# Two-layer attention, mLSTM and pooling step with product-key expert layers

A Trainium2 kernel in Tile, and a series of changes to it. Each change is traced through the code, then its result is given.

Each of two layers first runs `mixing`, which projects 384 normalised tokens, runs attention, mLSTM and pooling, and adds the gated result to `X`; the float32 products in `project`, `project_T`, `up` and `down` are made of three passes over high and low halves. It then scores product keys and applies the selected experts in two ways. For the 256 tokens of the second stream, `dense` walks all 64 pairs of expert blocks: `up` runs 18 pairs ahead, `build` prepares the weights of the next group, and `weigh` and `down` accumulate into `po`. For the 128 prompt tokens, the generator `prompt_experts` gathers expert rows by index, up to 128 per step, and `dense` spreads its steps over the pairs, accumulating into `pp`. Tile supplies semaphores and slots; `behind` (`tc.keep_in_program_order`) and `tc.issue_after` fix some orders by hand.

## The inputs

The reference program's inputs, by name, type and shape:

~~~text
x_prompt: float32 [1, 128, 1024]
x_sample: float32 [1, 256, 1024]
cache_k: float32 [1, 2, 128, 2, 64]
cache_v: float32 [1, 2, 128, 2, 64]
state_C: float32 [1, 2, 2, 4, 64, 64]
state_n: float32 [1, 2, 2, 4, 64]
state_m: float32 [1, 2, 2, 4]
c: float32 [1, 1024]
c_ctx: float32 [1024]
w_mod: float32 [2, 1024, 6144]
b_mod: float32 [2, 6144]
norm1_g: float32 [2, 1024]
norm2_g: float32 [2, 1024]
w_in: float32 [2, 1024, 2064]
gate_b: float32 [2, 16]
attn_sink: float32 [2, 8]
mlstm_norm_g: float32 [2, 256]
pool_w: float32 [2, 4, 64, 64]
pool_scale: float32 [2, 256]
w_out: float32 [2, 1024, 1024]
peer_wq: float32 [2, 1024, 2048]
peer_keys: float32 [2, 8, 2, 128, 128]
peer_u: float32 [2, 16384, 1024]
peer_v: float32 [2, 16384, 1024]
final_norm_g: float32 [1024]
~~~

## The kernel

This version passes the check below. Parts that the changes do not touch are left out, as marked.

~~~python
from contextlib import ExitStack, contextmanager
import numpy as np
import concourse.bass as bass
import concourse.tile as tile
from concourse import mybir
from concourse._compat import with_exitstack
F32 = mybir.dt.float32
F16 = mybir.dt.float16
BF16 = mybir.dt.bfloat16
F32R = mybir.dt.float32r
I32 = mybir.dt.int32
U32 = mybir.dt.uint32
AF = mybir.ActivationFunctionType
ALU = mybir.AluOpType
AX = mybir.AxisListType
PSUM = bass.MemoryType.PSUM
P = 128
D = 1024
KC = 8
DEPTH = 2
NEXP = 16384
NEG = -1.0e30
EPS = 1e-6
HH = (0, 2, 1, 3)
T = 3 * P
TC = 16
GROUPS = ((0, 28), (28, 52), (52, 80), (80, 104), (104, 128))
GMAX = (28, 24)
NP = 64
NCH = 2 * P // TC
PSM = (dict(at=3, m=1, pm=1, pj=3), dict(at=3, m=2, pj=3))
NRAW = 4
LAG = 3
END = 7
HEAD = 36.0
EARLY = 8.0
LOOK = 18
GS = 16384.0
@with_exitstack
def tile_hybrid_step(ctx: ExitStack, tc: tile.TileContext, I, O):
    nc = tc.nc
    ve, ac, pe, gp, sy = nc.vector, nc.scalar, nc.tensor, nc.gpsimd, nc.sync
    cst = ctx.enter_context(tc.tile_pool(name="cst", bufs=1))
    ring = ctx.enter_context(tc.tile_pool(name="ring", bufs=1))
    sm = ctx.enter_context(tc.tile_pool(name="sm", bufs=1))
    dram = ctx.enter_context(tc.tile_pool(name="dram", bufs=1, space=bass.MemoryType.DRAM))
    def phase(name, side="left"):
        return tc.tile_pool(name=name, bufs=1, side=side, reuse_waits="tile")
    BANKS = {}
    @contextmanager
    def banks(name, **tags):
        with tc.tile_pool(name=name, bufs=1, space=PSUM, reuse_waits="tile") as pool:
            for tag, n in tags.items():
                BANKS[tag] = (pool, n)
            yield
            for tag in tags:
                del BANKS[tag]
    def bank(tag, name):
        pool, n = BANKS[tag]
        return pool.tile([P, 512], F32, tag=tag, bufs=n, name=name)
    def ld(name, shape, src, pool, tag=None, bufs=None):
        t = pool.tile(shape, F32, name=name, tag=tag or name, bufs=bufs)
        sy.dma_start(t, src)
        return t
    PASSES = ((0, 0), (0, 1), (1, 0))
    def split_into(hi, lo, src, eng=None):
        ac.copy(hi, src)
        return (eng or ve).tensor_sub(lo, src, hi.bitcast(F32))
    def load_split(src, name, eng=None):
        raw = ring.tile([P, 1024], F32, tag="raw", bufs=NRAW, name=f"{name}_r")
        sy.dma_start(raw, src)
        hi = ring.tile([P, 1024], F32R, tag="hi", bufs=3, name=f"{name}_h")
        lo = ring.tile([P, 1024], F32R, tag="lo", bufs=3, name=f"{name}_l")
        last = split_into(hi, lo, raw, eng)
        return hi, lo, last
    def mm3(out, a, b, first, last):
        for n, (x, y) in enumerate(PASSES):
            pe.matmul(out, a[x], b[y], start=first and n == 0, stop=last and n == 2, skip_group_check=True)
    behind = tc.keep_in_program_order
    ident = ld("ident", [P, P], I["c_ident"], cst)
    identb = cst.tile([P, P], BF16, name="identb")
    ve.tensor_copy(identb, ident)
    dmask = ld("dmask", [8, 2], I["c_dmask"], cst)
    iotaT = cst.tile([P, P, TC], F16, name="iotaT")
    iota16 = cst.tile([P, 16, 16], F16, name="iota16")
# ... lines 86 to 89 left out
    Z = [cst.tile([P, 4, 64], F32, name=f"Z{i}") for i in range(2)]
    for z in Z:
        gp.memset(z, 0.0)
    X = []
    xd = [dram.tile([3, P, D], F32, name=f"xd{l}") for l in range(DEPTH)]
    def load_x(pool, src, name):
        X[:] = [pool.tile([P, D], F32, tag="x", bufs=3, name=f"x{name}{i}") for i in range(3)]
        for i in range(3):
            sy.dma_start(X[i], src(i))
    condT = ld("condT", [P, KC, 2], I["condT"], cst)
    silu = cst.tile([P, KC, 32], F32, name="silu")
    ve.memset(silu, 0.0)
    ce = cst.tile([P, KC, 2], F32, name="ce")
# ... lines 103 to 106 left out
    def tsl(i):
        return slice(i * P, (i + 1) * P)
    def rsqrt(ms, n, name):
        v = sm.tile([P, 8], F32, name=f"rv_{name}", tag="rs_v", bufs=2)[:, :n]
        ve.tensor_scalar_add(v, ms, EPS)
        r = sm.tile([P, 8], F32, name=f"rr_{name}", tag="rs_r", bufs=3)[:, :n]
        t = sm.tile([P, 8], F32, name=f"rt_{name}", tag="rs_t", bufs=2)[:, :n]
# ... lines 114 to 122 left out
    def rms_scaled(pool, x, name):
        xn = pool.tile([P, D], F32, tag="r4", bufs=4, name=f"xn_{name}")
        ms = sm.tile([P, 1], F32, tag="ms", bufs=2, name=f"ms_{name}")
# ... lines 126 to 130 left out
    def normed_T(pool, dst, A, B, name, tag, natural=None):
        xns = [rms_scaled(pool, x, f"{name}{i}") for i, x in enumerate(X)]
        for k0 in range(0, KC, 2):
            raw = pool.tile([P, 2, T], F32, tag="r4", bufs=4, name=f"raw_{name}{k0}")
# ... lines 135 to 143 left out
            if natural is not None:
# ... lines 145 to 147 left out
                ac.copy(natural[:, k0 * P:(k0 + 2) * P], pt[:, 0:2 * P])
    def project(src, lhs, name, done):
        pj = [bank("pj", f"pj_{name}{i}") for i in range(3)]
        for u in range(4):
            w = load_split(src[u], f"w_{name}{u}", gp)
            for k in range(2):
                for i in range(3):
                    mm3(pj[i], lhs(2 * u + k, i), [t[:, k * 512:(k + 1) * 512] for t in w[:2]], u == 0 and k == 0,
                        u == 3 and k == 1)
        for i in range(3):
            done(i, pj[i])
    def project_T(src, rhs, name, done, blocks, tag):
        for b in blocks:
            pj = bank(tag, f"pj_{name}{b}")
            w = load_split(src[b], f"w_{name}{b}", gp)
            for k in range(KC):
                mm3(pj[:, 0:T], [t[:, tsl(k)] for t in w[:2]], rhs(k), k == 0, k == KC - 1)
            done(b, pj)
    MOD = [dict() for _ in range(DEPTH)]
    def modulation(l, parts, p1):
        m = MOD[l]
        if not m:
            m["bm"] = ld(f"bm{l}", [12, 512], I["b_mod"][l], cst, tag="bm", bufs=1)
            m["sel"] = ld(f"sel{l}", [12, 12, 32], I["c_sel12"], cst, tag="sel", bufs=1)
            m["nT"] = ld(f"nT{l}", [P, 2, KC], I["nT"][l], cst, tag="nT", bufs=2)
            m["T"] = cst.tile([P, 3, 4, 4, 2], F32, tag="modT", name=f"modT{l}", bufs=2)
            m["rows"] = {}
        for i in parts:
            pm = bank("pm", f"pm{l}{i}")
            for kc in range(KC):
                for hf in range(2):
                    w = ring.tile([P, 1024], F32, tag="raw", bufs=NRAW, name=f"wm{l}{i}{kc}{hf}")
                    sy.dma_start(w, I["w_mod"][l, tsl(kc), i * 2048 + hf * 1024:i * 2048 + (hf + 1) * 1024])
                    for jj in range(2):
                        j = 2 * hf + jj
                        pe.matmul(pm[32 * j:32 * j + 32, :], silu[:, kc, :], w[:, jj * 512:(jj + 1) * 512],
                                  start=(kc == 0), stop=False, skip_group_check=True)
            for j in range(4):
                pe.matmul(pm[32 * j:32 * j + 32, :], m["sel"][:, 4 * i + j, :], m["bm"], start=False, stop=True,
                          skip_group_check=True)
            row = p1.tile([P, 512], F32, tag="modr", name=f"mod{l}{i}")
            ac.copy(row, pm)
            if i > 0:
                m["rows"][i] = dram.tile([4, 32, 512], F32, name=f"modd{l}{i}")
                sy.dma_start(m["rows"][i].rearrange("a b c -> (a b) c"), row)
            pt = bank("pm", f"pmt{l}{i}")
            for q in range(4):
                pe.transpose(pt[:, tsl(q)], row[:, tsl(q)], ident)
            ve.tensor_copy(m["T"][:, i], pt.rearrange("p (q j c) -> p q j c", q=4, j=4)[:, :, :, 0:2])
            n = {0: 0, 2: 1}.get(i)
            if n is None:
                continue
            (ish, jsh), (isc, jsc) = (((0, 0), (0, 2)), ((1, 2), (2, 0)))[n]
            A = cst.tile([P, 2, KC], F32, tag=f"A{n}", bufs=2, name=f"A{l}{n}")
            B = cst.tile([P, 2, KC], F32, tag=f"B{n}", bufs=2, name=f"B{l}{n}")
            for c in range(2):
                for jj in range(2):
                    sl = slice(jj * 4, jj * 4 + 4)
                    ve.scalar_tensor_tensor(A[:, c, sl], m["T"][:, isc, :, jsc + jj, c], 1.0, m["nT"][:, n, sl],
                                            op0=ALU.add, op1=ALU.mult)
                    ve.tensor_copy(B[:, c, sl], m["T"][:, ish, :, jsh + jj, c])
            m[n] = (A, B)
    def gate_row(pool, l, which, cond, tag="r4", n=4):
        i, j0 = ((1, 0), (2, 2))[which]
        g = pool.tile([P, D], F32, tag=tag, bufs=n, name=f"g_{l}{which}{cond}")
        for jj in range(2):
            sy.dma_start(g[:, jj * 512:(jj + 1) * 512],
                         MOD[l]["rows"][i][j0 + jj, cond:cond + 1, :].to_broadcast([P, 512]))
        return g
    def residual(pool, i, py, g, h, name):
        sl = slice(h * 512, (h + 1) * 512)
        t = pool.tile([P, 512], F32, tag="r2", bufs=2, name=f"rs_{name}")
        ve.tensor_mul(t, py, g[:, sl])
        ve.tensor_add(X[i][:, sl], X[i][:, sl], t)
    def mixing(l, p1):
        msk_f = ld(f"msk{l}", [P, 2, P], I["c_mask"], p1, tag="r4", bufs=4)
        mskb = p1.tile([P, 2, P], BF16, name=f"mskb{l}", tag="mskb")
        ve.tensor_copy(mskb, msk_f)
# ... lines 226 to 230 left out
        ones = p1.tile([8, 2 * P], F32, tag="ones", name=f"ones{l}")
# ... lines 232 to 240 left out
        kaT = [p1.tile([P, P], F32, tag="kaT0", name=f"kaT{l}p"), p1.tile([P, 3 * P], F32, tag="kaT1", name=f"kaT{l}s")]
        sy.dma_start(kaT[1][:, 2 * P:3 * P], I["ckT"][l])
        hT = [p1.tile([P, KC, T], F32R, tag=f"hT{z}", name=f"h1T{l}{z}") for z in range(2)]
# ... lines 244 to 246 left out
        nat = [p1.tile([P, 1540], F32, tag="nat", bufs=3, name=f"nat{l}{i}") for i in range(3)]
# ... lines 248 to 252 left out
        qkT = p1.tile([P, 4, T], F32, tag="qkT", name=f"qkT{l}")
        qaT = p1.tile([P, 4, T], F32, tag="qaT", name=f"qaT{l}")
        def rope_apply(dst, src, i, nh, name):
            C = rope[:, i, 0, :]
# ... lines 257 to 259 left out
            t = p1.tile([P, 512], F32, tag="r2", bufs=2, name=f"rt_{name}")[:, :nh * 64]
# ... lines 261 to 268 left out
        rows = {}
        def got_T(b, pj):
            if b == 4:
                rows[1] = gates(1, 2, pj)
# ... lines 273 to 275 left out
        def gates(s, nt, pg):
            n = f"{s}{l}"
            L = nt * P
            c0 = 0 if s == 0 else P
            def row(name, own=False):
                return p1.tile([8, L], F32, tag=f"gr_{name}" + (str(s) if own else ""), name=f"{name}{n}")
# ... lines 282 to 289 left out
            on = ones[:, :L]
            def both(dst, data, init, op):
                ve.tensor_tensor_scan(t1, on, data, init, op0=ALU.mult, op1=op)
                ve.tensor_tensor_scan(t2[:, ::-1], on, data[:, ::-1], init, op0=ALU.mult, op1=op)
# ... lines 294 to 298 left out
            M = row("M", True)
# ... lines 300 to 308 left out
            for i in range(nt):
                pt = bank("m", f"gc{n}{i}")
                pe.transpose(pt[:, 0:8], t1[:, tsl(i)], ident[0:8, 0:8])
                col = p1.tile([P, 16], F32, tag="gcol", bufs=3, name=f"col{n}{i}")
# ... lines 313 to 318 left out
            if s == 0:
                ml = p1.tile([8, 1], F32, tag="mlast", name=f"ml{n}")
# ... lines 321 to 323 left out
            return a, nM, cols
        def got(grp):
            def f(i, pj):
                if grp == 0:
                    if i == 0:
                        ac.copy(q[i], pj)
                    else:
                        rope_apply(q[i], pj, i - 1, 8, f"q{l}{i}")
                    pt = bank("at", f"qT{l}{i}")
                    for j in range(4):
                        pe.transpose(pt[:, tsl(j)], q[i][:, tsl(j)], ident)
                    ac.copy(qaT[:, :, tsl(i)], pt.rearrange("p (j t) -> p j t", j=4))
                elif grp == 1:
                    if i == 0:
                        ac.copy(kv[i], pj[:, 0:256])
                        sy.dma_start(O["kv"][l], kv[i])
                    else:
                        rope_apply(kv[i][:, 0:128], pj[:, 0:128], i - 1, 2, f"k{l}{i}")
                        ac.copy(kv[i][:, 128:256], pj[:, 128:256])
                    gp.memset(vx[i][:, :, 64:65], 1.0)
                    ac.copy(vx[i][:, :, 0:64], pj[:, 256:512].rearrange("p (h d) -> p h d", h=4))
                    pk = bank("at", f"kT{l}{i}")
                    pe.transpose(pk[:, 0:P], kv[i][:, 0:P], ident)
                    ac.copy(kaT[0] if i == 0 else kaT[1][:, tsl(i - 1)], pk[:, 0:P])
                else:
                    ac.activation(og[i], pj[:, 0:256], AF.Exp, scale=-1.0)
                    ac.copy(xp[i], pj[:, 256:512])
                    ve.tensor_scalar_add(og[i], og[i], 1.0)
                    ve.reciprocal(og[i], og[i])
            return f
        project_T(I["w_int"][l], rhs, f"t{l}", got_T, (4, 0, 1, 2, 3), "pj")
        for grp in (1, 0):
            project(I["w_in"][l, grp], lhs, f"i{grp}{l}", got(grp))
        mixT = [[p1.tile([P, 4, T], F32R, tag=f"mixT{z}", name=f"mixT{l}{z}") for z in range(2)]]
        def mix_out(k0, k1, c, src):
            m = mixT[k0 // 4]
            k0, k1 = k0 % 4, k0 % 4 + k1 - k0
            split_into(m[0][:, k0:k1, c], m[1][:, k0:k1, c], src)
        def mlstm_w(s):
            n = f"{s}{l}"
            nt = 2 if s else 1
            t00 = 1 if s else 0
            L = nt * P
            a, nM, _ = rows[s]
            ls = slice(t00 * P, t00 * P + L)
            W, Wk, dls = {}, [], []
            Wall = p1.tile([P, 6 if s else 2, 4, P], F32, tag="W", name=f"W{n}")
            for st in range(nt):
                sc = slice(st * P, (st + 1) * P)
                KQ = p1.tile([P, 2, 2, L], F32, tag="r4", bufs=4, name=f"KQs{n}{st}")
                for half in range(2):
                    b = bank("m", f"KQ{n}{st}{half}")
                    hs = slice(half * 64, half * 64 + 64)
                    for blk in range(2):
                        pe.matmul(b[:, blk * L:(blk + 1) * L], qkT[hs, 2 + blk, tsl(t00 + st)], qkT[hs, blk, ls],
                                  start=True, stop=True)
                    ac.copy(KQ[:, half], b[:, :2 * L].rearrange("p (b t) -> p b t", b=2))
                for d in range(2):
                    for tt in range(nt):
                        if (d == 0 and st > tt) or (d == 1 and st < tt):
                            continue
                        b = bank("m", f"arg{n}{st}{d}{tt}")
                        pe.matmul(b, a[:, sc], e8[:, d * 4:d * 4 + 4, :], start=True, stop=False, skip_group_check=True)
                        for h in range(4):
                            pe.matmul(b[:, tsl(h)], e8[:, d * 4 + h, :], nM[:, tsl(tt)], start=False, stop=(st != tt),
                                      skip_group_check=True)
                        if st == tt:
                            pe.matmul(b, identb, mskb[:, 1 - d, :].unsqueeze(1).to_broadcast([P, 4, P]), start=False,
                                      stop=True, skip_group_check=True)
                        w = Wall[:, len(Wk)]
                        Wk.append((st, d, tt))
                        ac.activation(w, b.rearrange("p (h t) -> p h t", h=4), AF.Exp)
                        if s == 0:
                            dl = p1.tile([P, 4], F32, tag=f"dl{d}", name=f"dl{n}{d}")
                            ve.tensor_copy(dl, w[:, :, P - 1 if d == 0 else 0])
                            dls.append(dl)
                        ve.tensor_mul(w, w, KQ.rearrange("p h b t -> p (h b) t")[:, :, tsl(tt)])
                        W[st, d, tt] = w
            return W, dls
        def mlstm_out(s, W, dls):
            n = f"{s}{l}"
# ... lines 405 to 407 left out
            for tt in range(nt):
                i = t00 + tt
                num = p1.tile([P, 2, 2, 2, 65], F32, tag="mnum", name=f"num{n}{tt}")
                col = cols[tt]
                for half in range(2):
                    if s:
                        pq = bank("m", f"iq{n}{tt}{half}")
                        hs = slice(half * 64, half * 64 + 64)
                        for blk in range(2):
                            pe.matmul(pq[:, blk * 130:(blk + 1) * 130], qkT[hs, blk, tsl(i)], C0[hs, blk, :, :],
                                      start=True, stop=True)
                        e1 = col[:, 8:16].rearrange("p (d h b) -> p h b d", d=2, h=2)[:, half]
                        ve.tensor_mul(num[:, half], pq[:, 0:260].rearrange("p (b d e) -> p b d e", b=2, d=2),
                                      e1.unsqueeze(3).to_broadcast([P, 2, 2, 65]))
                    pi = bank("m", f"in{n}{tt}{half}")
                    pv = pi[:, 0:260].rearrange("p (b d e) -> p b d e", b=2, d=2)
                    for blk in range(2):
                        for d in range(2):
                            sts = [st for st in range(nt) if (st, d, tt) in W]
                            for st in sts:
                                hh = half * 2 + blk
                                pe.matmul(pv[:, blk, d, :], W[st, d, tt][:, hh, :], vx[t00 + st][:, hh, :],
                                          start=(st == sts[0]), stop=(st == sts[-1]), skip_group_check=True)
                    if s:
                        ve.tensor_add(num[:, half], num[:, half], pv)
                    else:
                        ac.copy(num[:, half], pv)
                den = p1.tile([P, 8], F32, tag="mden", name=f"den{n}{tt}")
                en = col[:, 0:8].rearrange("p (d h b) -> p h b d", d=2, h=2)
                dv = den.rearrange("p (h b d) -> p h b d", h=2, b=2)
                for half in range(2):
                    nq = num[:, half, :, :, 64]
                    ve.scalar_tensor_tensor(dv[:, half], nq, -1.0, nq, op0=ALU.mult, op1=ALU.max)
                    ve.tensor_max(dv[:, half], dv[:, half], en[:, half])
                ve.reciprocal(den, den)
                hr = p1.tile([P, 8, 64], F32, tag="mhr", name=f"hr{n}{tt}")
# ... lines 444 to 446 left out
                hm = p1.tile([P, 4, 64], F32, tag="mhm", name=f"hm{n}{tt}")
# ... lines 448 to 450 left out
                ms = p1.tile([P, 4], F32, tag="mms", name=f"mms{n}{tt}")
# ... lines 452 to 462 left out
            if s == 0:
# ... lines 464 to 466 left out
                kn = p1.tile([P, 2, 2, 64], F32, tag="r1", bufs=2, name=f"kn{n}")
                ac.copy(kn, pk[:, 0:256].rearrange("p (b h e) -> p h b e", b=2, h=2))
                for d in range(2):
                    wkk = p1.tile([P, 4, 64], F32, tag="r1", bufs=2, name=f"wk{n}{d}")
# ... lines 471 to 475 left out
                    co = p1.tile([64, 260], F32, tag="r1", bufs=2, name=f"co{n}{d}")
                    ac.copy(co, pc[0:64, 0:260])
                    sy.dma_start(O["st_C"][l, :, d], co)
        def attention(i, tag):
            n = f"{i}{l}"
            ka = kaT[0] if i == 0 else kaT[1]
            vs = [kv[0][:, P:2 * P]] if i == 0 else [kv[1][:, P:2 * P], kv[2][:, P:2 * P], cv]
            nkp = len(vs)
            nk = nkp * P
            po = bank(tag, f"oT{n}")
            nh = 2 if i else 4
            for g in range(2):
                gs = slice(g * 64, g * 64 + 64)
                for j0 in range(0, 4, nh):
                    m = f"{n}{g}{j0}"
                    small = lambda tag: p1.tile([P, 4], F32, tag=tag, bufs=2, name=f"{tag}{m}")[:, :nh]
                    mx, nm, es, sums = small("amx"), small("anm"), small("aes"), small("asum")
                    heads = []
                    if i == 0:
                        b = bank(tag, f"S{m}")
                        for j in range(4):
                            pe.matmul(b[:, tsl(j)], qaT[gs, j, tsl(i)], ka[gs, :], start=True, stop=True)
                            heads.append(b[:, tsl(j)])
                        ve.reduce_max(mx, b.rearrange("p (j k) -> p j k", j=4), axis=AX.X)
                    else:
                        for j in range(nh):
                            b = bank(tag, f"S{m}{j}")
                            pe.matmul(b[:, :nk], qaT[gs, j0 + j, tsl(i)], ka[gs, :], start=True, stop=False)
                            pe.matmul(b[:, tsl(2 - i)], identb, mskb[:, i - 1, :], start=False, stop=True)
                            heads.append(b[:, :nk])
                            ve.reduce_max(mx[:, j:j + 1], b[:, :nk], axis=AX.X)
                    sk = sinkb[:, g * 4 + j0:g * 4 + j0 + nh]
                    ve.scalar_tensor_tensor(nm, mx, 0.125, sk, op0=ALU.mult, op1=ALU.max)
                    ve.tensor_scalar_mul(nm, nm, -1.0)
                    ve.tensor_add(es, sk, nm)
                    ac.activation(es, es, AF.Exp)
                    Pt = p1.tile([P, nh, nk], F32, tag="attP", bufs=2, name=f"P{m}")
                    for j in range(nh):
                        ac.activation(Pt[:, j, :], heads[j], AF.Exp, bias=nm[:, j:j + 1], scale=0.125,
                                      accum_out=sums[:, j:j + 1])
                    ve.tensor_add(sums, sums, es)
                    ve.reciprocal(sums, sums)
                    for j in range(nh):
                        ve.tensor_scalar_mul(Pt[:, j, :], Pt[:, j, :], sums[:, j:j + 1])
                    PT = p1.tile([P, nkp, nh * P], F32, tag="attPT", bufs=2, name=f"PT{m}")
                    per = 512 // (nh * P)
                    for k0 in range(0, nkp, per):
                        b = bank(tag, f"PT{m}{k0}")
                        kps = range(k0, min(nkp, k0 + per))
                        for kp in kps:
                            for j in range(nh):
                                pe.transpose(b[:, tsl((kp - k0) * nh + j)], Pt[:, j, tsl(kp)], ident)
                        ac.copy(PT[:, k0:k0 + len(kps), :], b[:, 0:len(kps) * nh * P].rearrange("p (k x) -> p k x", k=len(kps)))
                    for kp in range(nkp):
                        pe.matmul(po[gs, j0 * P:(j0 + nh) * P], vs[kp][:, gs], PT[:, kp, :], start=(kp == 0),
                                  stop=(kp == nkp - 1), skip_group_check=True)
            mix_out(0, 4, tsl(i), po.rearrange("p (j t) -> p j t", j=4))
        def pooling(s):
            n = f"{s}{l}"
            L = 2 * P if s else P
            cs = slice(P, T) if s else slice(0, P)
            for pr in range(2):
                pp = bank("at", f"pp{n}{pr}")
                for gg in range(2):
                    g = pr * 2 + gg
                    gc = slice(gg * 64, gg * 64 + 64)
                    if s == 0:
                        pe.matmul(pp[gc, 0:P], xp[0][:, g * 64:(g + 1) * 64], band_p[:, g, :], start=True, stop=True,
                                  skip_group_check=True)
                        continue
                    xs = [xp[1 + st][:, g * 64:(g + 1) * 64] for st in range(2)]
                    for tt in range(2):
                        pe.matmul(pp[gc, tsl(tt)], xs[tt], band_s[:, tt, g, 0:P], start=True, stop=False,
                                  skip_group_check=True)
                        u0 = P if tt else P - 8
                        pe.matmul(pp[gc, u0:u0 + 8], xs[1 - tt], band_s[:, 1 - tt, g, P:P + 8], start=False, stop=True,
                                  skip_group_check=True)
                pd = p1.tile([P, 256], F32, tag="r1", bufs=2, name=f"pd{n}{pr}")
                ac.copy(pd[:, :L], pp[:, :L])
                p2 = bank("at", f"pq{n}{pr}")
                pe.matmul(p2[:, :L], pw[:, pr, :], pd[:, :L], start=True, stop=True)
                pr_ = p1.tile([P, 256], F32, tag="r1", bufs=2, name=f"pr{n}{pr}")
                ac.activation(pr_[:, :L], p2[:, :L], AF.Copy, scale=psc[:, pr:pr + 1])
                mix_out(6 + pr, 7 + pr, cs, pr_[:, :L].unsqueeze(1))
        attention(1, "at")
        w1 = mlstm_w(1)
        project(I["w_in"][l, 2], lhs, f"i2{l}", got(2))
        mixT.append([p1.tile([P, 4, T], F32R, tag=f"hT{z}", name=f"mixU{l}{z}") for z in range(2)])
        attention(2, "pj")
        mlstm_out(1, *w1)
        w0 = mlstm_w(0)
        attention(0, "at")
        mlstm_out(0, *w0)
        for s in range(2):
            pooling(s)
        if l == 0:
            modulation(0, (1, 2), p1)
            modulation(1, (0, 1, 2), p1)
        gr = [gate_row(p1, l, 0, c) for c in range(2)]
        for h in range(2):
            project(I["w_out"][l, h], lambda k, i: [t[:, k % 4, tsl(i)] for t in mixT[k // 4]], f"o{h}{l}",
                    lambda i, pj: residual(p1, i, pj, gr[min(i, 1)], h, f"m{l}{h}{i}"))
    def queries(l, p2, hs, h2n):
        hT = [p2.tile([P, KC, T], F32R, tag=f"h2T{z}", name=f"h2T{l}{z}") for z in range(2)]
        with phase(f"nrm{l}") as p3:
            normed_T(p3, lambda k0: [(hT[0][:, k0:k0 + 2, :], hT[1][:, k0:k0 + 2, :], slice(0, T))], *MOD[l][1], f"h2{l}", "t",
                     natural=h2n)
        for k0 in range(0, KC, 4):
            for z in range(2):
                ac.copy(hs[z][:, k0:k0 + 4, :], hT[z][:, k0:k0 + 4, P:T].bitcast(F32))
        return hT
    def scores(l, p3, lay, hT):
        tv = [lay.tile([P, 16, 16], F32, tag="tv", bufs=3, name=f"tv{l}{i}") for i in range(3)]
        ti = [lay.tile([P, 16, 16], U32, tag="ti", bufs=3, name=f"ti{l}{i}") for i in range(3)]
        for grp in range(4):
            kT = p3.tile([P, 4, P], F32, tag="keysT", bufs=2, name=f"kT{l}{grp}")
            sy.dma_start(kT, I["keysT"][l, :, grp * 4:grp * 4 + 4])
            qT = p3.tile([P, 4, T], F32, tag="qT", bufs=2, name=f"qT{l}{grp}")
            project_T(I["w_q"][l], lambda k: [t[:, k, :] for t in hT], f"q{grp}{l}",
                      lambda b, pj: ac.copy(qT[:, b - 4 * grp, :], pj[:, 0:T]), range(4 * grp, 4 * grp + 4), "q")
            for i in (1, 2, 0):
                pss = bank("t", f"pss{l}{grp}{i}")
                for b in range(4):
                    pe.matmul(pss[:, tsl(b)], qT[:, b, tsl(i)], kT[:, b, :], start=True, stop=True)
                sc = p3.tile([P, 4, P], F32, tag="scores", bufs=4, name=f"sc{l}{grp}{i}")
                ac.copy(sc, pss.rearrange("p (b k) -> p b k", b=4))
                for b in range(4):
                    hc = 4 * grp + b
                    top16(tv[i][:, hc, :], ti[i][:, hc, :], sc[:, b, :])
        return tv, ti
    def top16(vals, idx, src):
        ve.max(vals[:, 0:8], src)
        ve.max_index(idx[:, 0:8], vals[:, 0:8], src)
        ve.match_replace(out=src, in_to_replace=vals[:, 0:8], in_values=src, imm_value=-3.0e38)
        ve.max(vals[:, 8:16], src)
        ve.max_index(idx[:, 8:16], vals[:, 8:16], src)
    def routing(l, p2, i, tv, ti):
        n = f"{l}{i}"
        cand = p2.tile([P, 8, 112], F32, tag="cand", name=f"cand{n}")
# ... lines 615 to 620 left out
        bv = p2.tile([P, 8, 16], F32, tag="bv", name=f"bv{n}")
        bp = p2.tile([P, 8, 16], U32, tag="bp", name=f"bp{n}")
# ... lines 623 to 626 left out
        s4 = p2.tile([P, P], U32, tag="s4", name=f"s4{n}")
        s2 = p2.tile([P, P], U32, tag="s2", name=f"s2{n}")
        ve.tensor_single_scalar(s4, bpf, 4, op=ALU.logical_shift_right)
        ve.tensor_single_scalar(s2, bpf, 2, op=ALU.logical_shift_right)
        af = p2.tile([P, P], F16, tag="af", name=f"af{n}")
        ve.scalar_tensor_tensor(af, s2, -12.0, s4, op0=ALU.add, op1=ALU.max)
        bf = p2.tile([P, P], F16, tag="bf", name=f"bf{n}")
        b4 = p2.tile([P, P], F16, tag="b4", name=f"b4{n}")
# ... lines 635 to 638 left out
        for c, pos in enumerate((af, bf)):
            tif = p2.tile([P, 8, 16, 16], F16, tag="tif", name=f"tif{n}{c}")
            ac.copy(tif, ti.rearrange("p (h c) k -> p h c k", c=2)[:, :, c, :].unsqueeze(3).to_broadcast([P, 8, 16, 16]))
            oh = p2.tile([P, 8, 16, 16], F16, tag="oh", bufs=1, name=f"oh{n}{c}")
# ... lines 643 to 649 left out
            ix = p2.tile([P, 8, 16], F32, tag=f"ix{c}", name=f"ix{n}{c}")
# ... lines 651 to 653 left out
        gt = p2.tile([P, 8, 16], F32, tag="gate", name=f"gt{n}")
        ve.tensor_sub(gt, bv, bv[:, :, 0:1].to_broadcast([P, 8, 16]))
        ac.activation(gt, gt, AF.Exp)
        gs = p2.tile([P, 8], F32, tag="gs", bufs=2, name=f"gs{n}")
# ... lines 658 to 660 left out
        return sel[0], sel[1], gt.rearrange("p h k -> p (h k)")
    def slot_tables(l, lay, i, i1, i2, gt, tabs):
        c = tsl(i - 1)
        for k, src in enumerate((i1, i2, gt)):
# ... lines 665 to 671 left out
    class Experts:
        def __init__(self, l, lay, hs, tabs):
            self.l, self.lay, self.hs, self.tabs = l, lay, hs, tabs
            self.G, self.acts = {}, {}
            self.next = 0
        def build(self, p3, g, c, tag, eng=ve):
# ... lines 678 to 680 left out
            if c == 0:
                self.G[g] = self.gpool[g % 2].tile([P, GMAX[g % 2], 2 * P], F32, tag="G", name=f"G{l}{g}")
            ts_ = slice(c * TC, (c + 1) * TC)
            o2 = p3.tile([P, P, TC], F16, tag="o2", bufs=2, name=f"o2{l}{g}{c}")
            ve.tensor_tensor(o2, iotaT, tabs[1][:, ts_].unsqueeze(1).to_broadcast([P, P, TC]), op=ALU.is_equal)
            o1 = p3.tile([P, 3, GMAX[0], TC], F16, tag="o1", bufs=2, name=f"o1{l}{g}{c}")
            self.built = ve.tensor_tensor(o1[:, 2, 0:n], iotaT[:, r0:r1, :], tabs[0][:, ts_].unsqueeze(1).to_broadcast([P, n, TC]),
                                          op=ALU.is_equal)
            for z in range(2):
                eng.tensor_mul(o1[:, z, 0:n], o1[:, 2, 0:n], tabs[2 + z][:, ts_].unsqueeze(1).to_broadcast([P, n, TC]))
            pg = bank(tag, f"G{l}{g}{c}")
            for t in range(TC):
                for z in range(2):
                    m = pe.matmul(pg[:, t * n:(t + 1) * n], o2[:, :, t], o1[:, z, 0:n, t], start=(z == 0), stop=(z == 1),
                                  skip_group_check=True)
                    if t == z == 0:
                        behind(m)
            ac.activation(self.G[g][:, 0:n, ts_], pg[:, 0:TC * n].rearrange("p (t i) -> p i t", t=TC), AF.Copy, scale=1.0 / GS)
        def up(self, engs=(ve, ve)):
            l, bp = self.l, self.next
            if bp == NP:
                return
            self.next += 1
            pa = bank("A", f"A{l}{bp}")
            for j in range(2):
                *u, last = load_split(I["u_T"][l, 2 * bp + j], f"u{l}{bp}{j}", engs[j])
                if engs[j] is gp:
                    self.last = last
                for k in range(KC):
                    mm3(pa[:, j * 256:(j + 1) * 256], [t[:, tsl(k)] for t in u[:2]], [t[:, k, :] for t in self.hs], k == 0,
                        k == KC - 1)
            gl = self.lay.tile([P, 2, 2 * P], F32, tag="gl", bufs=LOOK - 1, name=f"gl{l}{bp}")
            ac.activation(gl, pa.rearrange("p (j t) -> p j t", j=2), AF.Gelu)
            self.acts[bp] = gl
        def weigh(self, p3, bp):
            l = self.l
            g = next(g for g, (r0, r1) in enumerate(GROUPS) if 2 * bp < r1)
            r = 2 * bp - GROUPS[g][0]
            gl = self.acts.pop(bp)
            behind(ve.tensor_mul(gl, gl, self.G[g][:, r:r + 2, :]))
            w = [p3.tile([P, 2, 2 * P], F32R, tag=f"W{z}", bufs=2, name=f"W{l}{bp}{z}") for z in range(2)]
            split_into(w[0], w[1], gl)
            return w
        def down(self, po, bp, w, engs):
            l = self.l
            for j in range(2):
                e0 = l * NEXP + (2 * bp + j) * P
                *v, last = load_split(I["peer_v"][e0:e0 + P, :], f"v{l}{bp}{j}", engs[j])
                if engs[j] is gp:
                    self.last = last
                for i in range(2):
                    for h in range(2):
                        mm3(po[i][h], [t[:, j, tsl(i)] for t in w], [t[:, h * 512:(h + 1) * 512] for t in v],
                            bp == 0 and j == 0, bp == NP - 1 and j == 1)
    def prompt_experts(l, p4, h2n, ef, gt0, pp):
        ei = p4.tile([P, P], I32, tag="ei", name=f"ei{l}")
# ... lines 737 to 739 left out
        eT = p4.tile([P, P], I32, tag="eT", name=f"eT{l}")
        ve.tensor_copy(eT, pt[:, 0:P])
        dots = p4.tile([P, P], F32, tag="dots", name=f"dots{l}")
        wT = p4.tile([P, 4, 32], F32, tag="wT", name=f"wT{l}")
        def gather(table, off, name):
            t = p4.tile([P, D], F32, tag="gath", bufs=5, name=name)
# ... lines 746 to 748 left out
        for k in range(2 * P + LAG):
            if k < P:
                late[k] = gather("peer_u", ei[:, k:k + 1], f"gu{l}{k}")
            elif k < 2 * P:
                t0, c = divmod(k - P, 4)
                late[k] = gather("peer_v", eT[:, 32 * c + t0:32 * c + t0 + 1], f"gv{l}{t0}{c}")
            j = k - LAG
            if j == P:
                ac.activation(dots, dots, AF.Gelu)
                ve.tensor_mul(dots, dots, gt0)
                pt = bank("A", f"wT{l}")
                behind(pe.transpose(pt[:, 0:P], dots, ident))
                pp.extend(bank("A", f"pp{l}{h}") for h in range(2))
                ve.tensor_copy(wT, pt[:, 0:P].rearrange("p (c i) -> p c i", c=4))
            if 0 <= j < P:
                u = late.pop(j)
                behind(ve.scalar_tensor_tensor(u, u, 1.0, h2n, op0=ALU.mult, op1=ALU.mult, accum_out=dots[:, j:j + 1]))
            elif j >= P:
                t0, c = divmod(j - P, 4)
                z = Z[t0 % len(Z)]
                if c == 0:
                    ve.tensor_copy(z[:, :, 32:33], wT[:, :, t0:t0 + 1])
                v = late.pop(j)
                for h in range(2):
                    behind(pe.matmul(pp[h][32 * c:32 * c + 32, :], z[:, c, 32 - t0:64 - t0], v[:, h * 512:(h + 1) * 512],
                                     start=(t0 == 0), stop=(t0 == 31), skip_group_check=True))
            yield
    def group_of(bp):
        return next(g for g, (r0, r1) in enumerate(GROUPS) if 2 * bp < r1)
    def dense(l, ex, p3, po, others, done):
        span = [2 if bp + LOOK < NP else 1 for bp in range(NP)]
        first, last = 0, NP - END
        total, past, had = sum(span[first:last]), 0, done
        for bp in range(NP):
            if first <= bp < last:
                past += span[bp]
            want = had + (2 * P + LAG - had) * past // total
            g = group_of(bp)
            r0, r1 = GROUPS[g]
            chunks = range(0)
            if g + 1 < len(GROUPS):
                n = r1 - r0 - 4
                chunks = range(min(NCH, NCH * (2 * bp - r0) // n), min(NCH, NCH * (2 * bp + 2 - r0) // n))
            held = {ve: 1.3 + 1.0 * len(chunks) + (1.2 * (want - done) if want < P else 0.0), gp: 1.1 * (want - done)}
            cost = {ve: 1.15, gp: 2.35}
            held[gp] += cost[gp]
            engs = [gp]
            for _ in range(3 if span[bp] == 2 else 1):
                e = min((ve, gp), key=lambda e: held[e] + cost[e])
                held[e] += cost[e]
                engs.append(e)
            ex.up(engs[2:])
            for c in chunks:
                ex.build(p3, g + 1, c, "A")
            ex.down(po, bp, ex.weigh(p3, bp), engs)
            if done < want:
                with tc.issue_after(ex.last.ins):
                    while done < want:
                        next(others, None)
                        done += 1
    xs = ctx.enter_context(ExitStack())
    load_x(xs.enter_context(phase("x0", "right")), lambda i: I["x_s"][(i - 1) * P:i * P, :] if i else I["x_p"], "0")
    for l in range(DEPTH):
        with banks(f"psm{l}", **PSM[l]), phase(f"p1_{l}") as p1:
            if l == 0:
                modulation(0, (0,), p1)
            mixing(l, p1)
        with banks(f"pse{l}", A=4), phase(f"lay{l}") as lay:
            tabs = [lay.tile([P, 2 * P], F16, tag=f"tab{k}", name=f"tab{l}{k}") for k in range(4)]
            ef = lay.tile([P, P], F32, tag="ef", name=f"ef{l}")
            gt0 = lay.tile([P, P], F32, tag="gt0", name=f"gt0{l}")
            h2n = lay.tile([P, D], F32, tag="h2n", name=f"h2n{l}")
            hs = [lay.tile([P, KC, 2 * P], F32R, tag=f"hs{z}", name=f"hs{l}{z}") for z in range(2)]
            ex = Experts(l, lay, hs, tabs)
            with ExitStack() as psd, ExitStack() as psr, ExitStack() as route, ExitStack() as most:
                psr.enter_context(banks(f"psr{l}", t=2, q=2))
                with phase(f"p2_{l}") as p2:
                    for i in range(3):
                        sy.dma_start(xd[l][i], X[i])
                    hT = queries(l, p2, hs, h2n)
                    xs.close()
                    gat = most.enter_context(phase(f"gat{l}", "right"))
                    pick = route.enter_context(phase(f"pick{l}", "right"))
                    with phase(f"sco{l}") as p3:
                        tv, ti = scores(l, p3, pick, hT)
                p3 = most.enter_context(phase(f"exp{l}"))
                ex.gpool = [p3, None]
                pp = []
# ... lines 837 to 849 left out
                def ahead(n):
                    nonlocal ups
                    while ups < n:
                        ex.up((gp, gp))
                        ups += 1
# ... lines 855 to 859 left out
                for cost in route_latents():
                    ahead(min(LOOK, clock / 5.2))
                    clock += cost
                    if clock - since > EARLY * done:
                        with tc.issue_after(ex.last.ins):
                            next(others)
                        done += 1
                        clock += 1.2
                ahead(LOOK)
                route.close()
                psr.close()
                psd.enter_context(banks(f"psd{l}", po=4))
                po = [[bank("po", f"po{l}{i}{h}") for h in range(2)] for i in range(2)]
                ex.gpool[1] = most.enter_context(phase(f"godd{l}", "right"))
                dense(l, ex, p3, po, others, done)
                most.close()
                load_x(xs.enter_context(phase(f"x{l + 1}", "right")), lambda i: xd[l][i], f"{l + 1}")
                with phase(f"p4_{l}", "right") as p4:
                    gr = [gate_row(p4, l, 1, c, "gr", 2) for c in range(2)]
                    for i in range(3):
                        for h in range(2):
                            residual(p4, i, po[i - 1][h] if i else pp[h], gr[min(i, 1)], h, f"f{l}{i}{h}")
    with phase("fin") as fin:
        fng = ld("fng", [P, D], I["fng"].broadcast_to([P, D]), fin)
        for i in range(3):
# ... lines 885 to 927 left out
def _layout(x):
    A = np.ascontiguousarray
# ... lines 930 to 948 left out
    def tiled(w):
        return A(w.reshape(DEPTH, 4, 2, P, -1, 512).transpose(0, 4, 1, 3, 2, 5).reshape(DEPTH, -1, 4, P, 1024))
    def blocks(w):
        return A(w.reshape(DEPTH, KC, P, -1, P).transpose(0, 3, 2, 1, 4).reshape(DEPTH, -1, P, KC * P))
# ... lines 953 to 982 left out
    C = np.concatenate([x["state_C"][0], x["state_n"][0][..., None]], -1)
# ... lines 984 to 986 left out
_OUTS = {"y_p": (P, D), "y_s": (2 * P, D), "kv": (DEPTH, P, 256), "st_C": (DEPTH, 64, 2, 260), "st_m": (DEPTH, 8, 1)}
def _outputs(r):
# ... lines 989 to 992 left out
    C = r["st_C"].reshape(DEPTH, 64, 2, 4, 65).transpose(0, 2, 3, 1, 4)[:, :, inv]
# ... lines 994 to 997 left out
def kernel(**inputs):
# ... lines 999 to 1003 left out
    I = {k: nc.dram_tensor(f"in_{k}", v.shape, mybir.dt.from_np(v.dtype), kind="ExternalInput").ap() for k, v in arrays.items()}
    O = {k: nc.dram_tensor(f"out_{k}", s, F32, kind="ExternalOutput").ap() for k, s in _OUTS.items()}
# ... lines 1006 to 1010 left out
~~~

## The check

Each version is built for the chip and then run in the instruction-level simulator with its race detector on. The run must end, and the outputs must be finite and agree with the reference within bounds. A version can fail by a data race (a PSUM bank conflict among them), a semaphore race, a deadlock, NaN or inf, wrong values, a read of memory that it has not written, or a refusal by the build. The simulator fills memory that was never written with NaN and refuses most reads of bytes that still belong to an earlier tile. Tile gives a tile its slot at its first write; tiles of one tag take their slots in the order in which the code first writes them, while other ready work may be reordered; a deadlock over slots is found when the kernel is built.

## Change 1, to the kernel above

~~~diff
--- before.py
+++ after.py
@@ -30,6 +30,7 @@
 NCH = 2 * P // TC
 PSM = (dict(at=3, m=1, pm=1, pj=3), dict(at=3, m=2, pj=3))
 NRAW = 4
+ORDER = "gate qk kv q att1 w1 ox att2 out1 w0 att0 out0 pool mod1 mod2 next"
 LAG = 3
 END = 7
 HEAD = 36.0
@@ -351,9 +352,6 @@
                     ve.tensor_scalar_add(og[i], og[i], 1.0)
                     ve.reciprocal(og[i], og[i])
             return f
-        project_T(I["w_int"][l], rhs, f"t{l}", got_T, (4, 0, 1, 2, 3), "pj")
-        for grp in (1, 0):
-            project(I["w_in"][l, grp], lhs, f"i{grp}{l}", got(grp))
         mixT = [[p1.tile([P, 4, T], F32R, tag=f"mixT{z}", name=f"mixT{l}{z}") for z in range(2)]]
         def mix_out(k0, k1, c, src):
             m = mixT[k0 // 4]
@@ -557,20 +555,30 @@
                 pr_ = p1.tile([P, 256], F32, tag="r1", bufs=2, name=f"pr{n}{pr}")
                 ac.activation(pr_[:, :L], p2[:, :L], AF.Copy, scale=psc[:, pr:pr + 1])
                 mix_out(6 + pr, 7 + pr, cs, pr_[:, :L].unsqueeze(1))
-        attention(1, "at")
-        w1 = mlstm_w(1)
-        project(I["w_in"][l, 2], lhs, f"i2{l}", got(2))
-        mixT.append([p1.tile([P, 4, T], F32R, tag=f"hT{z}", name=f"mixU{l}{z}") for z in range(2)])
-        attention(2, "pj")
-        mlstm_out(1, *w1)
-        w0 = mlstm_w(0)
-        attention(0, "at")
-        mlstm_out(0, *w0)
-        for s in range(2):
-            pooling(s)
-        if l == 0:
-            modulation(0, (1, 2), p1)
-            modulation(1, (0, 1, 2), p1)
+        w = {}
+        def pool_input():
+            project(I["w_in"][l, 2], lhs, f"i2{l}", got(2))
+            mixT.append([p1.tile([P, 4, T], F32R, tag=f"hT{z}", name=f"mixU{l}{z}") for z in range(2)])
+        steps = {
+            "gate": lambda: project_T(I["w_int"][l], rhs, f"t{l}", got_T, (4,), "pj"),
+            "qk": lambda: project_T(I["w_int"][l], rhs, f"t{l}", got_T, range(4), "pj"),
+            "q": lambda: project(I["w_in"][l, 0], lhs, f"i0{l}", got(0)),
+            "kv": lambda: project(I["w_in"][l, 1], lhs, f"i1{l}", got(1)),
+            "ox": pool_input,
+            "att0": lambda: attention(0, "at"),
+            "att1": lambda: attention(1, "at"),
+            "att2": lambda: attention(2, "pj"),
+            "w0": lambda: w.update({0: mlstm_w(0)}),
+            "w1": lambda: w.update({1: mlstm_w(1)}),
+            "out0": lambda: mlstm_out(0, *w[0]),
+            "out1": lambda: mlstm_out(1, *w[1]),
+            "pool": lambda: (pooling(0), pooling(1)),
+            "mod1": lambda: modulation(0, (1,), p1) if l == 0 else None,
+            "mod2": lambda: modulation(0, (2,), p1) if l == 0 else None,
+            "next": lambda: modulation(1, (0, 1, 2), p1) if l == 0 else None,
+        }
+        for step in ORDER.split():
+            steps[step]()
         gr = [gate_row(p1, l, 0, c) for c in range(2)]
         for h in range(2):
             project(I["w_out"][l, h], lambda k, i: [t[:, k % 4, tsl(i)] for t in mixT[k // 4]], f"o{h}{l}",
~~~

The projection, attention, mLSTM, pooling and modulation calls at the end of `mixing` become entries of a `steps` dictionary, run in the sequence that the string `ORDER` gives. Two things are to be checked: whether `ORDER` runs every producer of `rows`, `w`, `mixT` and `MOD` before its consumers, and whether the last read of `hT` still precedes the first write of the `mixU` tiles in its slots.

`ORDER` starts with block 4 and then blocks 0 to 3 of `w_int`, followed by groups 1 and 0 of `w_in`, which is the sequence that the tuple `(4, 0, 1, 2, 3)` and the loop over `(1, 0)` gave. Every `got_T` block, and with it `rows[1]`, is therefore done before "w1" and "w0". Those two store `w[1]` and `w[0]`, which "out1" and "out0" unpack later. `mixT[0]` exists before the first step, and "ox" appends `mixT[1]` before "pool" indexes it with `k0` 6 and 7. "mod1", "mod2" and "next" pass parts 1, 2 and (0, 1, 2) in the old sequence, `if not m` skips a second set-up, and `gate_row` reads `rows[1]` of `MOD` after the loop. All producers come first.

The tags `hT0` and `hT1` have one slot each in `p1`. The projections through `lhs` and `rhs` are "gate", "qk", "kv", "q" and "ox", and `pool_input` calls `project` before it makes the `mixU` tiles. Only a `mix_out` with `k0` of 4 or more writes those tiles, in steps after "ox". No reader of `hT` waits for such a write, so the slots pass over.

Verdict: it passes the check.

Result: the version passed the check.

## Change 2, on top of change 1

~~~diff
--- before.py
+++ after.py
@@ -24,15 +24,17 @@
 HH = (0, 2, 1, 3)
 T = 3 * P
 TC = 16
+TH = 8
 GROUPS = ((0, 28), (28, 52), (52, 80), (80, 104), (104, 128))
 GMAX = (28, 24)
 NP = 64
 NCH = 2 * P // TC
 PSM = (dict(at=3, m=1, pm=1, pj=3), dict(at=3, m=2, pj=3))
 NRAW = 4
-ORDER = "gate qk kv q att1 w1 ox att2 out1 w0 att0 out0 pool mod1 mod2 next"
+ORDER = "kv q gate qk att1 w1 ox att2 out1 w0 att0 out0 pool mod1 mod2 next"
+SHARE = 0.6
 LAG = 3
-END = 7
+END = 5
 HEAD = 36.0
 EARLY = 8.0
 LOOK = 18
@@ -696,6 +698,19 @@
                                           op=ALU.is_equal)
             for z in range(2):
                 eng.tensor_mul(o1[:, z, 0:n], o1[:, 2, 0:n], tabs[2 + z][:, ts_].unsqueeze(1).to_broadcast([P, n, TC]))
+            if g:
+                for t0 in range(0, TC, TH):
+                    pg = bank(tag, f"G{l}{g}{c}{t0}")
+                    for t in range(TH):
+                        m = pe.matmul(pg[:, t * 2 * n:(t + 1) * 2 * n], o2[:, :, t0 + t], o1[:, 0:2, 0:n, t0 + t], start=True,
+                                      stop=True, skip_group_check=True)
+                        if t == 0:
+                            behind(m)
+                    dst = self.G[g][:, 0:n, c * TC + t0:c * TC + t0 + TH]
+                    hi, lo = pg[:, 0:TH * 2 * n].rearrange("p (t z i) -> z p i t", t=TH, z=2)
+                    ac.activation(dst, hi, AF.Copy, scale=1.0 / GS)
+                    behind(ve.scalar_tensor_tensor(dst, lo, 1.0 / GS, dst, op0=ALU.mult, op1=ALU.add))
+                return
             pg = bank(tag, f"G{l}{g}{c}")
             for t in range(TC):
                 for z in range(2):
@@ -790,7 +805,9 @@
         for bp in range(NP):
             if first <= bp < last:
                 past += span[bp]
-            want = had + (2 * P + LAG - had) * past // total
+            cut, mid = max(P + LAG, had), SHARE * total
+            want = round(had + (cut - had) * past / mid if past < mid else
+                         cut + (2 * P + LAG - cut) * (past - mid) / (total - mid))
             g = group_of(bp)
             r0, r1 = GROUPS[g]
             chunks = range(0)
~~~

For groups after the first, `build` computes both halves of `o1` in one matmul per token and sums them on the way out; `ORDER`, `END` and the formula for `want` also change. Two things are to be checked: whether `hi` and `lo` pick the right columns of each `pg`, and whether the "A" slots come free in first-write order beside `pp` and the `behind` chains.

Each new matmul streams `o1[:, 0:2, 0:n, t0 + t]`, with z outside i, into 2n columns of `pg`, and `"p (t z i) -> z p i t"` reads them back in that order. Eight tokens fill 384 or 448 of the 512 columns. A start clears status bits and not data (the Trainium skill's PSUM page), so earlier tokens survive. `hi` and `lo` are right.

"A" has four slots. With `END` 5, `total` is 105 and `mid` 63; in bp 31 `past` is 64 and `want` at least 134, so step 131 has run and both `pp` tiles hold slots until `residual`. `up` in iteration bp makes pair bp + 18, and with 17 `gl` slots its Gelu needs the slot that `weigh` of bp + 1 frees.

In bp 32, chunk 8 of group 3 is built between `up` and `weigh`. The `pa` of bp 31 waits for a `gl` slot, the `pa` of bp 32 stands behind it, and `pp` has the other two, so `pg` gets none. The new `behind(ve.scalar_tensor_tensor(...))` waits for `pg`. The `behind(ve.tensor_mul(gl, gl, ...))` of `weigh` follows it in the kept VectorE order, and only that multiply leads to a free `gl` slot. The circle is closed.

Verdict: it deadlocks.

Result: the version deadlocked.

~~~text
DeadlockException: Deadlock detected!
Tile gl049_10481 (needed by I-10482, InstActivation from kernel.py::736) is waiting for a slot of tag 'gl' of pool 'lay0' (bufs=17); all of that tag's slots are held by gl032_7770, gl033_7923, gl034_8098, gl035_8250, gl036_8430, gl037_8610, gl038_8762, gl039_8942, gl040_9094, gl041_9269, gl042_9449, gl043_9573, gl044_9697, gl045_9850, gl046_10002, gl047_10177, gl048_10329.
Tile o20310_11018 (needed by I-11019, InstTensorTensor from kernel.py::695) is waiting for a slot of tag 'o2' of pool 'exp0' (bufs=2); all of that tag's slots are held by o2038_10679, o2039_10849.
Tile o10310_11020 (needed by I-11021, InstTensorTensor from kernel.py::697) is waiting for a slot of tag 'o1' of pool 'exp0' (bufs=2); all of that tag's slots are held by o1038_10681, o1039_10851.
[cut]
~~~

## Change 3, to the kernel above

~~~diff
--- before.py
+++ after.py
@@ -30,8 +30,10 @@
 NCH = 2 * P // TC
 PSM = (dict(at=3, m=1, pm=1, pj=3), dict(at=3, m=2, pj=3))
 NRAW = 4
+ORDER = "kv q gate qk att1 w1 ox att2 out1 w0 att0 out0 pool mod1 mod2 next"
+SHARE = 0.6
 LAG = 3
-END = 7
+END = 5
 HEAD = 36.0
 EARLY = 8.0
 LOOK = 18
~~~

The constants `ORDER` and `SHARE` are added and `END` goes from 7 to 5, so `dense` spreads the steps of `others` over two more iterations. Two things are to be checked: whether `want` still reaches `2 * P + LAG` before the loop over `bp` ends, and whether the kernel's behaviour is independent of the new names `ORDER` and `SHARE`.

`last` is now 59, and `span[0:59]` holds 46 twos and 13 ones, so `total` is 105. In bp 58 `past` equals 105 and `want` is `had + (259 - had)`, which is 259, with five iterations still to come. The inner `while` issues every step up to that count, so the 259 steps of `prompt_experts` are complete before `residual` reads `pp`.

For every bp, `past // 105` in place of 103 makes `want` equal or smaller, so `pp` takes its two "A" slots no earlier than it did. The steps that move into bp 57 and 58 meet no competition for "A": `up` returns at once from bp 46 on, because `self.next` has reached 64, and the last group, bp 52 to 63, has no chunks to build. Four gathered tiles are live at most, against five `gath` slots, and the pools of `most` stay open until `dense` returns.

`ORDER` and `SHARE` appear in no printed line. The kernel above runs without defining either name, so a line that read one would already have stopped it. The calls in `mixing` and the formula for `want` stand as written.

Verdict: it passes the check.

Result: the version passed the check.

## Change 4, to the kernel above

~~~diff
--- before.py
+++ after.py
@@ -777,12 +777,12 @@
         return next(g for g, (r0, r1) in enumerate(GROUPS) if 2 * bp < r1)
     def dense(l, ex, p3, po, others, done):
         span = [2 if bp + LOOK < NP else 1 for bp in range(NP)]
-        first, last = 0, NP - END
+        first, last = 0, NP - 4
         total, past, had = sum(span[first:last]), 0, done
         for bp in range(NP):
             if first <= bp < last:
                 past += span[bp]
-            want = had + (2 * P + LAG - had) * past // total
+            want = had + (2 * P - had) * past // total
             g = group_of(bp)
             r0, r1 = GROUPS[g]
             chunks = range(0)
~~~

In `dense`, the spreading window now ends at `NP - 4`, and `want` rises to `2 * P` where it rose to `2 * P + LAG`. Two things are to be checked: whether every step of `prompt_experts`, the `LAG` trailing ones included, is issued before `residual` reads `pp`, and whether the steps moved to later iterations still find their slots and open pools.

`prompt_experts` runs `k` over `range(2 * P + LAG)`, 259 steps, and step k consumes j = k - 3. `span[0:60]` sums to 106, so in bp 59 `want` becomes 256 and stays there. The `while` stops at `done` = 256, with steps 0 to 255 issued. No later line advances `others`: `dense` returns, `most.close()` follows, and `residual` reads `pp`.

Steps 256 to 258 are missing, which are j = 253, 254 and 255. `divmod(j - P, 4)` gives t0 = 31 with c = 1, 2 and 3. The slice `z[:, c, 32 - t0:64 - t0]` puts a token's weights in column t0 and zeros elsewhere, so only the t0 = 31 matmul fills row 32c + 31. Prompt tokens 63, 95 and 127 keep the zeros that the other matmuls wrote there. `residual` adds nothing for them, in both layers, and layer 1 computes keys and states from the damaged rows.

The second place holds: bp 57 to 59 have neither an `up` nor a chunk, four of five `gath` slots are used, and the pools are open. The values are finite and wrong.

Verdict: it gives wrong values.

Result: the version gave wrong values.

~~~text
output 0 (1, 128, 1024): relative error 2.567e-01 (under 2e-2 is asked for); farthest at (0, 63, 16): 3.3454627990722656 for -2.8482649326324463
output 1 (1, 256, 1024): relative error 2.032e-04 (under 2e-2 is asked for); farthest at (0, 36, 992): -0.8628780841827393 for -0.8554427027702332
output 2 (1, 2, 128, 2, 64): relative error 8.448e-02 (under 2e-2 is asked for); farthest at (0, 1, 95, 1, 32): 1.5616211891174316 for -1.2471764087677002
output 3 (1, 2, 128, 2, 64): relative error 9.349e-02 (under 2e-2 is asked for); farthest at (0, 1, 63, 0, 51): -0.7492721676826477 for 1.902153730392456
output 4 (1, 2, 2, 4, 64, 64): relative error 6.064e-02 (under 2e-2 is asked for); farthest at (0, 1, 0, 1, 43, 22): -0.26687610149383545 for 0.017831245437264442
[cut]
~~~

## Change 5, to the kernel above

~~~diff
--- before.py
+++ after.py
@@ -813,7 +813,7 @@
             if l == 0:
                 modulation(0, (0,), p1)
             mixing(l, p1)
-        with banks(f"pse{l}", A=4), phase(f"lay{l}") as lay:
+        with banks(f"pse{l}", A=2), phase(f"lay{l}") as lay:
             tabs = [lay.tile([P, 2 * P], F16, tag=f"tab{k}", name=f"tab{l}{k}") for k in range(4)]
             ef = lay.tile([P, P], F32, tag="ef", name=f"ef{l}")
             gt0 = lay.tile([P, P], F32, tag="gt0", name=f"gt0{l}")
@@ -821,7 +821,7 @@
             hs = [lay.tile([P, KC, 2 * P], F32R, tag=f"hs{z}", name=f"hs{l}{z}") for z in range(2)]
             ex = Experts(l, lay, hs, tabs)
             with ExitStack() as psd, ExitStack() as psr, ExitStack() as route, ExitStack() as most:
-                psr.enter_context(banks(f"psr{l}", t=2, q=2))
+                psr.enter_context(banks(f"psr{l}", t=2, q=2, s=2))
                 with phase(f"p2_{l}") as p2:
                     for i in range(3):
                         sy.dma_start(xd[l][i], X[i])
~~~

The PSUM tag "A" goes from four banks to two, and the pool `psr` gains a tag "s" declared with two banks. Two things are to be checked: whether two "A" slots suffice for `pa`, `pg`, `wT` and the two `pp` tiles over their lifetimes, and whether the pools open together fit the eight banks with "s" declared.

In the printed lines "A" serves four kinds of tile. `pa` is freed by its Gelu, `pg` by its scaled copy and the `wT` transpose by `ve.tensor_copy`, but the two `pp` tiles, made at j = `P`, are read only by `residual`, after `dense` returns. Step 131 makes and writes them. Even with `had` 0, `want` is 135 in bp 26 (`past` 54 of `total` 103), while `up` goes on until bp 45 and chunks of group 3 until bp 37.

From there `pp` holds both slots, and the next `pa` waits for one. The next chunk's `pg` comes after that `pa` in the tag, so its first matmul, marked `behind(m)`, waits too. The `pp` matmuls of later steps are also marked `behind`, and follow the matmuls of `down`, whose `v` halves soon find no `hi` slot: the `u` halves of the waiting `pa` tiles keep all three. `residual` needs the sums closed by t0 = 31, which are among them. So `pp` waits for `pa`, and `pa` for `pp`: no slot is ever returned.

The banks fit: 2 for "A" and 2 each for "t" and "q" make six during routing, "s" takes none because no tile is made with it, and 2 + 4 with `po` make six afterwards. Space is not what fails.

Verdict: it deadlocks.

Result: the version deadlocked.

~~~text
DeadlockException: Deadlock detected!
Tile o2032_10572 (needed by I-10573, InstTensorTensor from kernel.py::685) is waiting for a slot of tag 'o2' of pool 'exp0' (bufs=2); all of that tag's slots are held by o2030_10221, o2031_10397.
Tile o1032_10574 (needed by I-10575, InstTensorTensor from kernel.py::687) is waiting for a slot of tag 'o1' of pool 'exp0' (bufs=2); all of that tag's slots are held by o1030_10223, o1031_10399.
Tile A044_10157 (needed by I-10164, InstMatmult from kernel.py::78) is waiting for a slot of tag 'A' of pool 'pse0' (bufs=2); all of that tag's slots are held by pp00_10133, pp01_10134.
Tile u0451_h_10367 (needed by I-10369, InstTensorCopy from kernel.py::67) is waiting for a slot of tag 'hi' of pool 'ring' (bufs=3); all of that tag's slots are held by u0440_h_10160, u0441_h_10190, u0450_h_10337.
[cut]
~~~
